# A change to a kernel

A Trainium2 kernel in raw Bass. Each change is traced through the code before it is run; then its result is given, and at the end why.

## The inputs

From the reference program:

~~~python
D_MODEL = 1024
BATCH = 1
SEQ = 256
DEPTH = 2
N_MIXERS = 2
N_SB_LAYERS = (DEPTH + 1) // 2
N_MLA_LAYERS = DEPTH // 2
Q_BLOCK = 128
EPS = 1e-6
SB_HEADS = 16
SB_HEAD_DIM = D_MODEL // SB_HEADS
MLA_HEADS = 16
MLA_Q_LORA = 256
MLA_KV_LORA = 128
MLA_NOPE_DIM = 64
MLA_ROPE_DIM = 32
MLA_V_DIM = 64
ROPE_THETA = 10000.0
D_FF = 2816
FFN_RESIDUAL_WEIGHT = 0.5
N_NORMS_PER_LAYER = 6
N_A_LAYERS = DEPTH // 2
N_B_LAYERS = DEPTH - N_A_LAYERS
M_HEADS = 4
M_DV = D_MODEL // M_HEADS
M_DK = M_DV // 2
M_CHUNK = 64
GATE_CAP = 15.0
M_QK_W = M_HEADS * M_DK
M_V_W = M_HEADS * M_DV
M_IN_COLS = 2 * M_QK_W + 2 * M_V_W + 2 * M_HEADS
M_SPLITS = [M_QK_W, 2 * M_QK_W, 2 * M_QK_W + M_V_W, 2 * M_QK_W + 2 * M_V_W, 2 * M_QK_W + 2 * M_V_W + M_HEADS]
A_HEAD_DIM = 64
A_Q_HEADS = D_MODEL // A_HEAD_DIM
A_KV_HEADS = 4
A_GROUP = A_Q_HEADS // A_KV_HEADS
WINDOW = 128
ROPE_DIM = A_HEAD_DIM // 4
ROPE_THETA_2 = 500000.0
D_FF_2 = 4 * D_MODEL
PLE_DIM = 256
LN_EPS = 1e-5
def setup_inputs(seed=0):
    out = dict(first_inputs(seed))
    for name, value in second_inputs(seed + 1).items():
        if name != "x":
            out[name + "_2"] = value
    return out
def setup_inputs(seed=0):
    import zlib
    import numpy as np
    out = dict(_drawn_inputs(seed))
    spreads = {}
    factors = {'a_b_igate_2': 64.0,
     'a_head_norm_g_2': 36.907,
     'kv_b_2': 8.0,
     'b_b_q_2': 50.167,
     'b_sinks_2': 8.0,
     'b_b_o_2': 4.262,
     'ple_b_gate_2': 8.0}
    for name, (base, spread) in spreads.items():
        noise = np.random.default_rng([zlib.crc32(name.encode()), seed]).standard_normal(out[name].shape)
        drawn = base * np.exp(spread * noise) if base else spread * noise
        out[name] = __import__('jax').numpy.asarray(drawn.astype(out[name].dtype))
    for name, factor in factors.items():
        out[name] = (out[name] * factor).astype(out[name].dtype)
    return out
~~~

## The kernel

This version passes the check below. Parts that the changes do not touch are left out, as marked.

~~~python
from contextlib import ExitStack
import numpy as np
import concourse.bass as bass
from concourse import mybir
F32 = mybir.dt.float32
F32R = mybir.dt.float32r
I32 = mybir.dt.int32
ALU = mybir.AluOpType
ACT = mybir.ActivationFunctionType
AX = mybir.AxisListType
P = 128
S = 256
T = S // P
D = 1024
KD = D // P
BANK = 512
RAW = 2
RING = 4
UNIT = 2048
GW = 256
FF = 2816
FG = FF // GW
# ... lines 23 to 26 left out
HEADS = 16
HD = 64
PAIRS = HEADS // 2
QB = 3 * P
# ... lines 31 to 34 left out
KV_HEADS = 4
# ... lines 36 to 61 left out
def build(nc, a, out):
    ctx = ExitStack()
    with ctx:
# ... lines 65 to 70 left out
        xTh = sb("turned_high", [P, KD, S], F32R)
        xTl = sb("turned_low", [P, KD, S], F32R)
        raw = sb("weights_raw", [P, RAW, UNIT])
        whi = sb("weights_high", [P, RING, UNIT], F32R)
        wlo = sb("weights_low", [P, RING, UNIT], F32R)
        hTh = sb("hidden_high", [P, 3, 2, S], F32R)
        hTl = sb("hidden_low", [P, 3, 2, S], F32R)
        hid = sb("hidden", [P, 3, BANK])
# ... lines 79 to 85 left out
        work = sb("work", [P, 13312])
# ... lines 87 to 104 left out
        acc = ctx.enter_context(nc.psum_tensor("acc", [P, T, D], F32))
        wk = ctx.enter_context(nc.psum_tensor("wk", [P, 4, BANK], F32))
# ... lines 107 to 109 left out
        unit_done = sem("unit_done")
        x_loaded = [sem(f"x_loaded_{t}") for t in range(T)]
        result = sem("result_ready")
# ... lines 113 to 133 left out
        hidden_high = sem("hidden_high_ready")
# ... lines 135 to 145 left out
        masks_ready = sem("masks_ready")
# ... lines 147 to 150 left out
        sbs = {n: sem("sb_" + n) for n in (
# ... lines 152 to 156 left out
        def col_units(w):
            return w.rearrange("(k p) (g n) -> g p k n", p=P, n=GW)
        def row_units(w):
            return w.rearrange("(g k p) n -> g p k n", p=P, k=2)
        def quarter_units(w):
            return w.rearrange("(h k p) (c n) -> h c p k n", p=P, k=4, n=BANK)
# ... lines 163 to 172 left out
        VECTORS = [(v, s, j) for s, name in enumerate(STAGES)
                   for j, v in enumerate(row_vectors(name, STAGES[:s].count(name)))]
        plan, at = [], 0
# ... lines 176 to 179 left out
        def slot(tensor, u, k):
            return tensor[:, u % tensor.shape[1], :].rearrange("p (k n) -> p k n", k=k)
        NARROW = {}
        for name, U, _ in plan:
# ... lines 184 to 187 left out
        def part(tensor, u):
# ... lines 189 to 191 left out
            return slot(tensor, u, k)[:, :, 0:n]
        def ffn_units(U, r):
            return U + max(3 * r - 1, 0), U + max(3 * r, 1), U + 3 * r + 1
        def mlp_up_unit(U, r):
            return U + (r if r < 2 else 2 * r - 2)
        def mlp_down_unit(U, r):
            return U + min(2 * r + 3, r + MG)
# ... lines 199 to 205 stand in the diff
        mla_v = work[:, 11264:13312].rearrange("p (t d) -> p t d", t=T)
        swa_q = work[:, 0:2048].rearrange("p (t h w) -> p t h w", t=T, h=HEADS)
        swa_kv = work[:, 2048:3072].rearrange("p (t n) -> p t n", t=T)
        swa_qT = work[0:HD, 3072:7168].rearrange("p (h s) -> p h s", s=S)
        swa_kT = work[0:HD, 7168:8192].rearrange("p (h s) -> p h s", s=S)
        ml_q = work[:, 0:1024].rearrange("p (h s) -> p h s", s=S)
        ml_k = work[:, 1024:2048].rearrange("p (h s) -> p h s", s=S)
        ml_v = work[:, 2048:4096].rearrange("p (t d) -> p t d", t=T)
        ml_gate = work[:, 4096:6144].rearrange("p (t d) -> p t d", t=T)
        ml_scores = work[:, 6144:7680].rearrange("p (h n) -> p h n", n=QB)
        ml_decay = work[:, 7680:9216].rearrange("p (h n) -> p h n", n=QB)
# ... lines 217 to 226 left out
        ml = {n: sem("mlstm_" + n) for n in (
            "consts", "bias_loaded", "o_kept", "gated", "biased", "tanh", "abs", "log", "gates_ready", "gates_turned",
            "m_ready", "floor_ready", "cols_turned", "spread", "cols_kept", "bounded", "decay_ready", "q_kept", "k_kept",
            "v_kept", "scores_ready", "weights_ready", "out_ready", "var_ready", "dev_ready")}
# ... lines 231 to 234 left out
        NMAX, SUMS, RECIP, SINKX, SMALL = range(5)
        ATT = ("rows_kept_v", "roped", "roped_v", "k_copied", "fill_ready", "fill_a", "fill_v", "v_kept", "scores_ready",
               "max_ready", "probs_ready", "probs_turned", "probs_kept", "out_ready", "sum_read", "sink_exp",
               "squares", "c_rows", "c_turned", "c_high", "c_kept")
        mla_s = {n: sem("mla_" + n) for n in ATT + ("in_ready", "q_rows", "v_first")}
        swa_s = {n: sem("swa_" + n) for n in ATT}
# ... lines 241 to 246 stand in the diff
            size = T * heads * n
            prods = [work[:, at + j * size:at + (j + 1) * size]
                     .rearrange("p (t h n) -> p t h n", t=T, h=heads) for j in range(4)]
            x1, x2 = rows[:, :, :, 0:n], rows[:, :, :, n:2 * n]
            for t in tiles:
                c = cos[:, t, :].unsqueeze(1).broadcast_to([P, heads, n])
                s_ = sin[:, t, :].unsqueeze(1).broadcast_to([P, heads, n])
                for dst, src, by in ((0, x1, c), (1, x2, s_), (2, x2, c), (3, x1, s_)):
                    last = E.tensor_tensor(prods[dst][:, t], src[:, t], by, ALU.mult)
                    if not (t == tiles[-1] and dst == 3):
                        order.count(last)
            order.link(last)
            for t in tiles:
                last = E.tensor_tensor(x1[:, t], prods[0][:, t], prods[1][:, t], ALU.subtract)
                order.count(last)
                last = E.tensor_tensor(x2[:, t], prods[2][:, t], prods[3][:, t], ALU.add)
# ... lines 263 to 268 left out
        def diagonal(ap):
            return ap.rearrange("p (b n) -> p b n", n=P)[:, 0:3:2, :]
        @block.sync
        def _(sp):
            def load(u, src, k, n):
                if u >= RAW:
                    sp.wait_ge(unit_ready, u - RAW + 1)
                sp.dma_start(slot(raw, u, k)[:, :, 0:n], src).then_inc(landed[u % RAW], 16)
            def ffn(U, l, f):
                w_in, w_out = ffn_in[l][f], ffn_out[l][f]
# ... lines 279 to 292 left out
            def quarters(U, w, col=0, halves=2):
                w = quarter_units(w[:, col:col + halves * BANK])
                for c in range(halves):
                    for h in range(2):
                        load(U + 2 * c + h, w[h, c], 4, BANK)
# ... lines 298 to 302 left out
            def columns(U, w, col, n):
                w = col_units(w[:, col:col + n * GW])
                for j in range(n):
                    load(U + j, w[j], 8, GW)
            for t in range(T):
                sp.dma_start(x[:, t, :], x_d[:, t, :]).then_inc(x_loaded[t], 16)
            sp.dma_start(gain_rows[0:12 * KD, :], g.rearrange("l n (k p) -> (l n k) p", p=P)).then_inc(gains_loaded, 16)
            sp.dma_start(gain_rows[12 * KD:12 * KD + 2, :],
                         a["mla_q_norm"].rearrange("l (k p) -> (l k) p", p=P)).then_inc(gains_loaded, 16)
            sp.dma_start(gain_rows[12 * KD + 2:NG, :], a["mla_kv_norm"]).then_inc(gains_loaded, 16)
            for t in range(2):
                sp.dma_start(pos_i[2 * t:2 * t + 2, :], a[("positions", "positions_2")[t]].rearrange(
                    "b (t p) -> (b t) p", p=P)).then_inc(pos_loaded, 16)
            for s, (name, U, n) in enumerate(plan):
                if name == "ffn":
                    ffn(U, n // 2, n % 2)
# ... lines 319 to 326 stand in the diff
                        load(U + h, w_in[h * BANK:(h + 1) * BANK, :].rearrange("(k p) n -> p k n", p=P), 4, MLA_IN)
                    w_uq = w_uq.rearrange("(k p) n -> p k n", p=P)
                    load(U + 2, w_uq[:, :, 0:D], 2, D)
                    load(U + 3, w_uq[:, :, D:D + BANK], 2, BANK)
                    load(U + 4, w_ukv.rearrange("(k p) n -> p k n", p=P), 1, UNIT)
                    by_rows(U + 5, a["mla_w_out"][0])
                if name == "mlstm":
                    w_in = a["a_w_in_2"][0]
                    quarters(U, w_in, 2 * D)
                    load(U + 4, w_in[:, 3 * D:3 * D + 2 * M_HEADS].rearrange("(k p) n -> p k n", p=P), 8, 2 * M_HEADS)
# ... lines 337 to 343 left out
                if name == "ple":
                    if s > 1:
                        sp.wait_ge(x_ready, T * (s - 1))
                    sp.dma_start(ple_rows, a["p_2"][n].rearrange("b (t p) n -> p (b t) n", p=P)).then_inc(p_loaded, 16)
# ... lines 348 to 351 left out
            for t in range(T):
                sp.wait_ge(x_ready, T * (len(STAGES) - 1) + t + 1)
                sp.dma_start(out_d[:, t, :], x[:, t, :]).then_inc(out_stored, 16)
            sp.wait_ge(out_stored, 16 * T)
        @block.gpsimd
        def _(pool):
# ... lines 358 to 367 left out
            nc.gpsimd.affine_select(out=neg_tri[:, :], in_=neg_tri[:, :], compare_op=ALU.is_ge, fill=0.0,
                                    base=0, pattern=[[-1, P]], channel_multiplier=1).then_inc(masks_ready, 1)
            nc.gpsimd.affine_select(out=later[:, :], in_=later[:, :], compare_op=ALU.is_gt, fill=0.0,
                                    base=0, pattern=[[1, P]], channel_multiplier=-1).then_inc(masks_ready, 1)
            for col, theta, width in ((0, 10000.0, ROPE), (16, 500000.0, ROPE2)):
                for j, f in enumerate(inverse_frequencies(theta, width)):
                    ins = nc.gpsimd.memset(inv_freq[:, col + j:col + j + 1], float(f))
                    ins.then_inc(freq_ready, 1)
# ... lines 376 to 388 left out
            def mla_stage():
                pool.wait_ge(trig_ready, 1)
                pool.wait_ge(mla_s["c_kept"], 8)
                pool.dma_start(mla_kT[NOPE:MLA_W, 1:HEADS, :],
                               mla_kT[NOPE:MLA_W, 0:1, :].broadcast_to([ROPE, HEADS - 1, S])).then_inc(mla_s["k_copied"], 16)
# ... lines 394 to 396 left out
            def mlstm_stage(s, nv):
# ... lines 398 to 408 left out
                for t in range(T):
                    pool.wait_ge(ml["o_kept"], t + 1)
                    nc.gpsimd.tensor_tensor(ml_gate[:, t, :], ml_gate[:, t, :], vec[:, nv % 3, :],
                                            ALU.mult).then_inc(ml["gated"], 1)
            def swa_stage():
# ... lines 414 to 419 left out
                rope(nc.gpsimd, order, swa_q[:, :, 8:HEADS, 0:ROPE2], sin2, cos2, ROPE2 // 2, 8192).then_inc(swa_s["roped"], 1)
            def vectors(upto):
                while sent[0] < min(upto, len(VECTORS)):
                    n = sent[0]
                    if n >= 3:
                        _, s, j = VECTORS[n - 3]
# ... lines 426 to 429 left out
                    v = VECTORS[n][0]
                    pool.dma_start(vec[:, n % 3, 0:v.shape[0]], v.partition_broadcast(P)).then_inc(vec_loaded[n % 3], 16)
                    sent[0] += 1
# ... lines 433 to 439 stand in the diff
            order = Chain(pool, pool_order)
            sent, used = [0], 0
            for s, (name, U, n) in enumerate(plan):
# ... lines 443 to 454 left out
        def _(pe):
            def wait_unit(u):
                pe.wait_ge(unit_ready, u + 1)
            def product(dst, left, right, first, last):
                (lh, ll), (rh, rl) = left, right
                nc.tensor.matmul(dst, lh, rh, start=first, stop=False)
                nc.tensor.matmul(dst, lh, rl, start=False, stop=False)
                return nc.tensor.matmul(dst, ll, rh, start=False, stop=last)
# ... lines 463 to 472 left out
            def turn_half(name, c):
                for t in range(T):
                    pe.wait_ge(mixed, MIXED_AT[name] + T * c + t + 1)
                    for k in range(4 * c, 4 * c + 4):
                        at = (k % 2) * S + t * P
# ... lines 478 to 493 left out
            def wait_turned(k, t):
                if fresh[t] is not None and k % 2 == 0:
                    pe.wait_ge(turned_kept, KD * fresh[t] + 4 * t + k // 2 + 1)
                if mix_fresh[0] is not None and k % 2 == 0:
                    pe.wait_ge(mix_kept, KD // 2 * mix_fresh[0] + k // 2 + 1)
                if k >= KD - 2:
                    fresh[t] = mix_fresh[0] = None
            def half_up(u, h, bank):
                wh, wl = slot(whi, u, 8), slot(wlo, u, 8)
# ... lines 503 to 507 left out
            def group_up(u, bank):
                wait_unit(u)
                half_up(u, 0, bank)
                half_up(u, 1, bank).then_inc(unit_done, 1)
            def group_rows(u, t, col):
                wh, wl = slot(whi, u, 8), slot(wlo, u, 8)
# ... lines 514 to 534 left out
            def down_tile(u, b, t, first, last):
                wh, wl = slot(whi, u, 2), slot(wlo, u, 2)
# ... lines 537 to 561 left out
            def row_tile(u, dst, k0, t, n):
                wh, wl = slot(whi, u, 4), slot(wlo, u, 4)
# ... lines 564 to 569 left out
            def row_product(U, dst, halves=2, n=BANK, last=False, turn_second=None):
                for c in range(halves):
                    u = U + 2 * c
                    if c == 0 and turn_second is not None:
                        open_rows(u, lambda j, t: row_tile(u + j, dst(t, 0), 4 * j, t, n), turn_second)
                    elif last and c == halves - 1:
                        for t in range(T):
                            for h in range(2):
                                if t == 0:
                                    wait_unit(u + h)
                                mm = row_tile(u + h, dst(t, c), 4 * h, t, n)
                                if t == T - 1:
                                    mm.then_inc(unit_done, 1)
                            if t == 0:
                                mm.then_inc(result, 1)
                    else:
                        for h in range(2):
                            wait_unit(u + h)
                            for t in range(T):
                                mm = row_tile(u + h, dst(t, c), 4 * h, t, n)
                            mm.then_inc(unit_done, 1)
            def out_product(U, name, o):
# ... lines 592 to 599 left out
                for t in range(T):
# ... lines 601 to 606 left out
                    if t == 0:
                        mm.then_inc(result, 1)
            def ffn(U, H, turn_second, between):
# ... lines 610 to 618 left out
                for r in range(2, FG):
                    gate, up, _ = ffn_units(U, r)
# ... lines 621 to 625 left out
            def mlp(U, H, turn_second, n):
# ... lines 627 to 633 left out
                for r in range(2, MG):
                    if r > 2:
                        group_up(mlp_up_unit(U, r), r % 3)
# ... lines 637 to 640 left out
                    for t in range(T):
                        mm = nc.tensor.transpose(wk[:, 3, k * S + t * P:k * S + (t + 1) * P],
                                                 ple_rows[:, t, k * P:(k + 1) * P], ident[:, :])
                mm.then_inc(ple_s["turned"], 1)
# ... lines 645 to 691 stand in the diff
                    if i == 0:
                        pe.wait_ge(sm["roped"], 2)
                    for b in range(2):
                        if i:
                            pe.wait_ge(sm["fill_v" if b else "fill_a"], 4)
                        for e in range(2):
                            for t in range(T):
                                at = BANK + e * S + t * P
                                mm = nc.tensor.transpose(acc[0:HD, b, at:at + P], swa_q[:, t, 8 + 4 * i + 2 * b + e, :],
                                                         ident[:, :])
                        mm.then_inc(sm["fill_ready"], 1)
                def scores(h):
                    s = wk[:, h % 2, :]
                    if h >= 2:
                        pe.wait_ge(sm["max_ready"], h - 1)
                    if late and h >= 8 and h % 2 == 0:
                        pe.wait_ge(sm["fill_v" if h % 4 else "fill_a"], 4 + (h >= 12))
                    nc.tensor.matmul(s[:, 0:P], qT[:, h, 0:P], kT(h)[:, 0:P], start=True, stop=True)
                    nc.tensor.matmul(s[:, P:QB], qT[:, h, P:S], kT(h), start=True, stop=True).then_inc(sm["scores_ready"], 1)
# ... lines 711 to 718 left out
                def values(h):
                    pe.wait_ge(sm["probs_kept"], h + 1)
                    if name == "mla" and h == 0:
                        pe.wait_ge(sm["v_kept"], 2)
                    if late and h == 8:
                        pe.wait_ge(sm["fill_a"], 5)
                        pe.wait_ge(sm["fill_v"], 5)
                    c = slice(h * HD, (h + 1) * HD)
                    p = probs_T[:, h % 2, :]
                    nc.tensor.matmul(acc[:, 0, c], p[:, 0:P], v(h, 0), start=True, stop=True)
                    nc.tensor.matmul(acc[:, 1, c], p[:, P:S], v(h, 0), start=True, stop=False)
                    nc.tensor.matmul(acc[:, 1, c], p[:, S:QB], v(h, 1), start=False, stop=True).then_inc(sm["out_ready"], 1)
# ... lines 731 to 748 left out
            def mla_stage(U, turn_second):
# ... lines 750 to 755 left out
                def q_tile(u, t, dsts):
                    wait_unit(u)
                    wh, wl = slot(whi, u, 2), slot(wlo, u, 2)
# ... lines 759 to 787 left out
                wh, wl = whi[:, u % RING, :], wlo[:, u % RING, :]
# ... lines 789 to 796 left out
                def v_tile(t):
                    wh, wl = slot(whi, u, HEADS), slot(wlo, u, HEADS)
# ... lines 799 to 823 left out
            def mlstm_stage(U, turn_second):
# ... lines 825 to 827 left out
                wh, wl = slot(whi, u, 8), slot(wlo, u, 8)
# ... lines 829 to 864 left out
                def scores(h):
                    z, q, k = wk[:, h, :], ml_q[:, h, :], ml_k[:, h, :]
                    nc.tensor.matmul(z[:, 0:S], k[:, 0:P], q, start=True, stop=True)
                    nc.tensor.matmul(z[:, S:QB], k[:, P:S], q[:, P:S], start=True, stop=True).then_inc(ml["scores_ready"], 1)
# ... lines 869 to 967 left out
        def _(act):
            chain = Chain(act, act_chain)
            A = nc.scalar.activation
# ... lines 971 to 976 left out
            def split_to(u):
                while next_unit[0] < min(u, TOTAL):
                    split(next_unit[0])
                    next_unit[0] += 1
# ... lines 981 to 986 left out
            def keep_turned(m, gain, t):
                r = slice(t * P, (t + 1) * P)
                for b in range(KD // 2):
# ... lines 990 to 993 left out
                    else:
                        for k in (2 * b, 2 * b + 1):
                            ins = A(xTh[:, k, r], wk[:, b, t * S + (k % 2) * P:t * S + (k % 2 + 1) * P], ACT.Copy,
# ... lines 997 to 1040 left out
            def leave_ple(n, U, m):
                act.preload_act_table_set("sigmoid_and_others")
                split_to(U + 2)
                for t in range(T):
                    act.wait_ge(ple_s["biased"], T * n + t + 1)
                    A(xn[:, t, :], xn[:, t, :], ACT.Sigmoid).then_inc(ple_s["gate"], 1)
# ... lines 1047 to 1050 left out
            def hidden_step(h, back, bank, buffer, func, unit, splits, last):
# ... lines 1052 to 1054 left out
                A(hid[:, buffer, :], wk[:, bank, :], func).then_inc(act_ready, 1)
                split(splits[0])
                act.wait_ge(hidden_made, h + 1)
                A(hTh[:, buffer].rearrange("p k s -> p (k s)"), hid[:, buffer, :], ACT.Copy).then_inc(hidden_high, 1)
                for u in splits[1:]:
                    split(u)
            def open_hidden(U, H, F, func, r):
# ... lines 1062 to 1065 left out
                if r == 1:
                    A(hid[:, 0, :].rearrange("p (t n) -> p t n", t=T), acc[:, :, 0:GW], func).then_inc(act_ready, 1)
                else:
                    for t in range(T):
                        A(hid[:, t, :], acc[:, t, 0:BANK], func).then_inc(act_ready, 1)
                split(U + 4)
                split(U + 5)
                for j in range(r):
                    act.wait_ge(hidden_turned, F + j + 1)
                    A(hTh[:, j].rearrange("p k s -> p (k s)"), wk[:, j, :], ACT.Copy).then_inc(hidden_high, 1)
            def ffn(U, H, F):
                open_hidden(U, H, F, ACT.Silu, 1)
                for r in range(1, FG):
                    gate = ffn_units(U, r)[0]
                    last = r == FG - 1
                    hidden_step(H + r, 2, 2 * (r % 2), r % 2, ACT.Silu, gate,
                                range(gate + 4, gate + (6 if last else 7)), last)
                next_unit[0] = U + 3 * FG + 2
            def mlp(U, H, F, n):
                open_hidden(U, H, F, ACT.Relu, 2)
                for r in range(2, MG):
                    up = mlp_up_unit(U, r)
                    hidden_step(H + r, 3, r % 3, r % 3, ACT.Relu, up, (up + 4, up + 5), False)
                next_unit[0] = U + 2 * MG + 2
                act.wait_ge(ple_s["turned"], n + 1)
# ... lines 1091 to 1123 stand in the diff
                        act.wait_ge(sm["fill_ready"], f - first + 1)
                        j = f - fills[0]
                        A(dst[0:width, 2 * j:2 * j + 2, :], wk[0:width, (f + shift) % 4, :].rearrange(
                            "p (e s) -> p e s", e=2), ACT.Copy).then_inc(sm["fill_a"], 1)
            def attention(name, o, sm, sink):
                def keep_probs(h):
                    act.wait_ge(sm["probs_turned"], h + 1)
                    if h >= 2:
                        act.wait_ge(sm["out_ready"], h - 1)
                    A(probs_T[:, h % 2, :], wk[:, 2 + h % 2, 0:QB], ACT.Copy).then_inc(sm["probs_kept"], 1)
                act.preload_act_table_set("natural_log_exp_and_others")
                for h in range(HEADS):
                    act.wait_ge(sm["max_ready"], h + 1)
                    for t, c in ((0, slice(0, P)), (1, slice(P, QB))):
                        e, at = hid[:, h % 3, c], 2 * h + t
                        ins = A(e, e, ACT.Exp, bias=att_stat[:, NMAX, at:at + 1], accum_out=att_stat[:, SUMS, at:at + 1])
                    ins.then_inc(sm["probs_ready"], 1)
                    if h:
                        keep_probs(h - 1)
                    if sink and h in (5, 6):
                        act.wait_ge(sm["fill_ready"], 2 * h - 3)
                        A(swa_qT[:, 4 * h - 12:4 * h - 10, :], acc[0:HD, 0, BANK:D].rearrange("p (e s) -> p e s", e=2),
                          ACT.Copy).then_inc(sm["fill_a"], 1)
                    if h == HEADS - 2:
                        keep_mixed(name, o, range(2))
                    if sink and h in (8, HEADS - 1):
                        c = slice(0, HEADS) if h == 8 else slice(HEADS, 2 * HEADS)
                        act.wait_ge(sm["sum_read"], (h + 1) // 8)
                        A(att_stat[:, SMALL, c], att_stat[:, SINKX, c], ACT.Exp).then_inc(sm["sink_exp"], 1)
                keep_probs(HEADS - 1)
            def mla_stage(U, o):
# ... lines 1155 to 1163 left out
                def keep_c(t):
                    r = slice(t * P, (t + 1) * P)
                    act.wait_ge(mla_s["c_turned"], t + 1)
                    for k, src in enumerate((wk[:, 0, t * P:(t + 1) * P], wk[:, 0, S + t * P:S + (t + 1) * P], wk[:, 1, r])):
                        ins = A(xTh[:, k, r], src, ACT.Copy, scale=gain_cols[:, 96 + k:97 + k])
                        if k:
                            ins.then_inc(mla_s["c_high"], 1)
# ... lines 1171 to 1176 left out
                A(work[:, D:D + BANK], wk[:, 2, :], ACT.Copy).then_inc(mla_s["fill_a"], 1)
# ... lines 1178 to 1264 left out
        def _(dve):
# ... lines 1266 to 1271 left out
            def split_to(u):
                while next_unit[0] < min(u, TOTAL):
                    split(next_unit[0])
                    next_unit[0] += 1
            def keep_turned(m, gain, t):
                r = slice(t * P, (t + 1) * P)
                for b in range(KD // 2):
# ... lines 1279 to 1282 left out
                    else:
                        for k in (2 * b, 2 * b + 1):
                            ins = V.scalar_tensor_tensor(xTl[:, k, r], wk[:, b, t * S + (k % 2) * P:t * S + (k % 2 + 1) * P],
# ... lines 1286 to 1343 left out
            def hidden_step(h, bank, buffer, unit, splits):
# ... lines 1345 to 1348 left out
                V.tensor_tensor(e, e, wk[:, bank, :], ALU.mult).then_inc(hidden_made, 1)
# ... lines 1350 to 1357 left out
            def open_hidden(U, H, r):
                split(U + 3)
                dve.wait_ge(unit_done, U + 2)
                if r == 1:
                    dve.wait_ge(act_ready, H + 1)
                    e = hid[:, 0, :].rearrange("p (t n) -> p t n", t=T)
                    V.tensor_tensor(e, e, acc[:, :, GW:2 * GW], ALU.mult).then_inc(hidden_made, 1)
                else:
                    for t in range(T):
                        dve.wait_ge(act_ready, H + t + 1)
                        V.tensor_tensor(hid[:, t, :], hid[:, t, :], acc[:, t, 0:BANK], ALU.mult).then_inc(hidden_made, 1)
# ... lines 1369 to 1375 left out
            def ffn(U, H):
                open_hidden(U, H, 1)
                for r in range(1, FG):
                    gate, up, _ = ffn_units(U, r)
                    hidden_step(H + r, 2 * (r % 2) + 1, r % 2, up, range(gate + 4, gate + (6 if r == FG - 1 else 7)))
                next_unit[0] = U + 3 * FG + 2
            def mlp(U, H, n):
# ... lines 1383 to 1385 left out
                    hidden_step(H + r, r % 3, r % 3, up, (up + 4, up + 5))
                next_unit[0] = U + 2 * MG + 2
                dve.wait_ge(ple_s["high"], n + 1)
# ... lines 1389 to 1429 stand in the diff
                    if f % 2:
                        dve.wait_ge(sm["fill_ready"], f - first + 1)
                        j = f - fills[0]
                        V.tensor_copy(dst[0:width, 2 * j:2 * j + 2, :], wk[0:width, (f + shift) % 4, :].rearrange(
                            "p (e s) -> p e s", e=2)).then_inc(sm["fill_v"], 1)
            def attention(name, o, U, sm, scale, bias, sink, after_two):
                def maxima(h):
# ... lines 1437 to 1442 left out
                    ins = V.tensor_reduce(both[:, 0:1], e[:, 0:P], AX.X, ALU.max, negate=True)
                    if sink:
                        chain.count(ins)
                    ins = V.tensor_reduce(both[:, 1:2], e[:, P:QB], AX.X, ALU.max, negate=True)
                    if sink:
                        chain.link(ins)
                        ins = V.tensor_scalar(both, both, minus_sinks[:, h:h + 1], None, ALU.min)
                    ins.then_inc(sm["max_ready"], 1)
# ... lines 1451 to 1457 left out
                def outputs(c):
                    dve.wait_ge(sm["out_ready"], 8 * c + 8)
# ... lines 1460 to 1465 left out
                    for t in range(T):
                        ins = V.tensor_tensor(xn[:, t, c * BANK:(c + 1) * BANK].rearrange("p (h w) -> p h w", w=HD),
                                              acc[:, t, c * BANK:(c + 1) * BANK].rearrange("p (h w) -> p h w", w=HD),
                                              r[:, :, t:t + 1].broadcast_to([P, 8, HD]), ALU.mult)
                        ins.then_inc(mixed, 1)
# ... lines 1471 to 1527 left out
                    V.tensor_copy(mla_v[:, t, :], acc[:, t, :]).then_inc(mla_s["v_kept"], 1)
# ... lines 1529 to 1532 left out
            def mlstm_stage(U):
# ... lines 1534 to 1565 left out
                for t in range(T):
                    ins = V.tensor_copy(ml_v[:, t, :], acc[:, t, :])
# ... lines 1568 to 1780 left out
~~~

## The check

Each version is built for the chip and then run in the instruction-level simulator with its race detector on. The run must end, and the outputs must be finite and agree with the reference within bounds. A version can fail by a data race, a semaphore race, a deadlock, NaN or inf, wrong values, a read of memory that it has not written, or a refusal by the build. The simulator fills memory that was never written with NaN and refuses most reads of bytes that still belong to an earlier tile. The race detector takes semaphore waits and drains, with what follows from them, as order. Queue order serves between TensorE's matmuls and transposes, except in the row-tile case below; on another engine it does not order a compute instruction's write after an earlier compute instruction's read, whatever the distance. It also counts as data races, when nothing orders them, two engines on one PSUM bank and 32-partition quadrant, reads included; two matmuls from different row tiles of one tiling mode into one bank and quadrant; and two Pool instructions in which different Q7 cores both read or both write the same 16 partitions, the cores being counted from each operand's start partition. A wait on an engine's compute instruction covers its earlier compute instructions. Most reads of SBUF or PSUM bytes last written under another tensor's name are refused, padding included.

## Change 1, to the kernel above

~~~diff
--- before.py
+++ after.py
@@ -199,7 +199,8 @@
         sb_q = work[:, 0:2048].rearrange("p (j s) -> p j s", s=S)
         sb_k = work[:, 2048:4096].rearrange("p (j s) -> p j s", s=S)
         sb_v = work[:, 4096:6144].rearrange("p (t d) -> p t d", t=T)
-        sb_a = work[:, 6144:6144 + 3 * QB].rearrange("p (b n) -> p b n", b=3)
+        sb_a = work[:, 6144:6144 + 4 * QB].rearrange("p (b n) -> p b n", b=4)
+        sb_e = work[:, 7680:7680 + 4 * QB].rearrange("p (b n) -> p b n", b=4)
         mla_q = work[:, 0:3072].rearrange("p (t h w) -> p t h w", t=T, h=HEADS)
         mla_qT = work[0:MLA_W, 3072:7168].rearrange("p (h s) -> p h s", s=S)
         mla_kT = work[0:MLA_W, 7168:11264].rearrange("p (h s) -> p h s", s=S)
@@ -241,6 +242,12 @@
         p_loaded = sem("ple_rows_loaded")
         ple_s = {n: sem("ple_" + n) for n in ("turned", "high", "kept", "biased", "gate", "projected", "times")}
         ple_rows = work[:, 12800:13312].rearrange("p (t n) -> p t n", t=T)
+        def sb_out(j, r=slice(0, S)):
+            if j < 6:
+                return hTh[:, j // 2, j % 2, r], hTl[:, j // 2, j % 2, r]
+            return xTh[:, j, r], xTl[:, j, r]
+        def sb_rows(n):
+            return wk[:, n, :] if n < 2 else acc[:, n % 2, BANK:D]
         def rope(E, order, rows, sin, cos, n, at, tiles=range(T)):
             heads = rows.shape[2]
             shape = [P, T, heads, n]
@@ -319,8 +326,13 @@
                 if name == "sb":
                     w_in, w_out = a["sb_w_in"][0], a["sb_w_out"][0]
                     quarters(U, w_in, 2 * D)
-                    columns(U + 4, w_in, 0, 8)
-                    quarters(U + 12, w_out)
+                    qk = col_units(w_in[:, 0:2 * D])
+                    for j in range(4):
+                        load(U + 4 + 2 * j, qk[j], 8, GW)
+                        load(U + 5 + 2 * j, qk[4 + j], 8, GW)
+                    w_out = quarter_units(w_out)
+                    for j, (h, c) in enumerate(((0, 1), (0, 0), (1, 0), (1, 1))):
+                        load(U + 12 + j, w_out[h, c], 4, BANK)
                 if name == "mla":
                     w_in, w_uq, w_ukv = a["mla_w_in"][0], a["mla_w_uq"][0], a["mla_w_ukv"][0]
                     for h in range(2):
@@ -433,7 +445,7 @@
             def sb_stage():
                 for h in range(HEADS):
                     pool.wait_ge(sbs["raw_ready"], h + 1)
-                    d = diagonal(sb_a[:, h % 3, :])
+                    d = diagonal(sb_a[:, h % 4, :])
                     nc.gpsimd.affine_select(out=d, in_=d, compare_op=ALU.is_gt, fill=0.0, base=0,
                                             pattern=[[0, 2], [1, P]], channel_multiplier=-1,
                                             ).then_inc(sbs["weights_ready"], 1)
@@ -645,47 +657,93 @@
                 last_down(U + 2 * MG - 2, H + MG - 1, 3, MG - 2, lambda: None)
             def sb_stage(U, turn_second):
                 row_product(U, lambda t, c: acc[:, t, c * BANK:(c + 1) * BANK], turn_second=turn_second)
-                for j in range(8):
-                    if j >= 4:
-                        pe.wait_ge(sbs["q_kept"], j - 3)
-                    group_up(U + 4 + j, j % 4)
-                pe.wait_ge(sbs["k_kept"], 4)
-                pe.wait_ge(sbs["v_kept"], 1)
-                pe.wait_ge(masks_ready, 2)
-                def scores(h):
-                    r = slice(HD * (h % 2), HD * (h % 2) + HD)
-                    z, q, k = wk[:, h % 4, :], sb_q[r, h // 2, :], sb_k[r, h // 2, :]
-                    nc.tensor.matmul(z[:, 0:S], k[:, 0:P], q, start=True, stop=False, skip_group_check=True)
-                    nc.tensor.matmul(z[:, S:QB], k[:, P:S], q[:, P:S], start=False, stop=False,
-                                     skip_group_check=True).then_inc(sbs["z_ready"], 1)
+                def group(n, half):
+                    if half == 0:
+                        wait_unit(U + 4 + n)
+                        if n >= 4:
+                            pe.wait_ge(sbs["k_kept" if n % 2 else "q_kept"], n // 2)
+                    wh, wl = slot(whi, U + 4 + n, 8), slot(wlo, U + 4 + n, 8)
+                    c = slice(half * P, (half + 1) * P)
+                    for k in range(KD):
+                        mm = product(sb_rows(n)[:, half * S:(half + 1) * S], (wh[:, k, c], wl[:, k, c]),
+                                     (xTh[:, k, :], xTl[:, k, :]), k == 0, k == KD - 1)
+                    if half:
+                        mm.then_inc(unit_done, 1)
+                def out_tile(u, c, k0, t):
+                    wait_unit(u)
+                    wh, wl = slot(whi, u, 4), slot(wlo, u, 4)
+                    for k in range(4):
+                        mm = product(acc[:, t, c * BANK:(c + 1) * BANK], sb_out(k0 + k, slice(t * P, (t + 1) * P)),
+                                     (wh[:, k, :], wl[:, k, :]), k0 + k == 0, k0 + k == KD - 1)
+                    return mm
+                def scores(p):
+                    pe.wait_ge(sbs["q_kept"], p // 2 + 1)
+                    pe.wait_ge(sbs["k_kept"], p // 2 + 1)
+                    if p >= 2:
+                        pe.wait_ge(sbs["raw_ready"], 2 * p - 2)
+                    heads = [(wk[:, (2 * p + e) % 4, :], sb_q[HD * e:HD * e + HD, p, :], sb_k[HD * e:HD * e + HD, p, :])
+                             for e in range(2)]
+                    for z, q, k in heads:
+                        nc.tensor.matmul(z[:, 0:S], k[:, 0:P], q, start=True, stop=False, skip_group_check=True)
+                    for z, q, k in heads:
+                        nc.tensor.matmul(z[:, S:QB], k[:, P:S], q[:, P:S], start=False, stop=False,
+                                         skip_group_check=True).then_inc(sbs["z_ready"], 1)
                 def tails(h):
                     pe.wait_ge(sbs["softplus_ready"], h + 1)
-                    z, sp = wk[:, h % 4, :], hid[:, h % 3, :]
+                    z, sp = wk[:, h % 4, :], sb_e[:, h % 4, :]
                     nc.tensor.matmul(z[:, 0:S], neg_tri[:, :], sp[:, 0:S], start=False, stop=False, skip_group_check=True)
                     nc.tensor.matmul(z[:, P:S], neg_ones[:, :], sp[:, S:QB], start=False, stop=False, skip_group_check=True)
                     nc.tensor.matmul(z[:, S:QB], neg_tri[:, :], sp[:, S:QB], start=False, stop=True,
                                      skip_group_check=True).then_inc(sbs["logits_ready"], 1)
-                def values(h):
-                    j, b = h // 2, HD * (h % 2)
-                    pe.wait_ge(sbs["weights_ready"], h + 1)
-                    if j >= 2 and h % 2 == 0:
-                        pe.wait_ge(sbs["out_kept"], j - 1)
-                    o, w = acc[b:b + HD, j % 2, :], sb_a[:, h % 3, :]
-                    nc.tensor.matmul(o[:, 0:S], sb_v[:, 0, h * HD:(h + 1) * HD], w[:, 0:S], start=True, stop=False,
-                                     skip_group_check=True)
-                    nc.tensor.matmul(o[:, P:S], sb_v[:, 1, h * HD:(h + 1) * HD], w[:, S:QB], start=False, stop=True,
-                                     skip_group_check=True).then_inc(sbs["out_ready"], 1)
-                for step in range(HEADS + 5):
-                    if step < HEADS:
-                        if step >= 4:
-                            pe.wait_ge(sbs["raw_ready"], step - 3)
-                        scores(step)
-                    if 0 <= step - 3 < HEADS:
-                        tails(step - 3)
-                    if step >= 5:
-                        values(step - 5)
-                pe.wait_ge(sbs["out_kept"], PAIRS)
-                row_product(U + 12, lambda t, c: acc[:, t, c * BANK:(c + 1) * BANK], last=True)
+                def values(p):
+                    pe.wait_ge(sbs["weights_ready"], 2 * p + 2)
+                    if p >= 2:
+                        pe.wait_ge(sbs["out_kept"], p - 1)
+                    heads = [(acc[HD * e:HD * e + HD, p % 2, :], sb_a[:, (2 * p + e) % 4, :], (2 * p + e) * HD) for e in range(2)]
+                    for o, w, at in heads:
+                        nc.tensor.matmul(o[:, 0:S], sb_v[:, 0, at:at + HD], w[:, 0:S], start=True, stop=False,
+                                         skip_group_check=True)
+                    for o, w, at in heads:
+                        nc.tensor.matmul(o[:, P:S], sb_v[:, 1, at:at + HD], w[:, S:QB], start=False, stop=True,
+                                         skip_group_check=True).then_inc(sbs["out_ready"], 1)
+                halves = iter([(n, half) for n in range(8) for half in range(2)])
+                def groups(count):
+                    for _ in range(count):
+                        group(*next(halves))
+                groups(4)
+                pe.wait_ge(sbs["v_kept"], 1)
+                groups(1)
+                pe.wait_ge(masks_ready, 2)
+                behind = {0: 2, 1: 2, 2: 1, 3: 2, 4: 3}
+                for p in range(PAIRS):
+                    scores(p)
+                    if p == 5:
+                        groups(1)
+                    if p >= 1:
+                        tails(2 * p - 2)
+                        tails(2 * p - 1)
+                    if p >= 2:
+                        values(p - 2)
+                    groups(behind.get(p, 0))
+                    if p == 6:
+                        pe.wait_ge(sbs["out_kept"], PAIRS // 2)
+                        out_tile(U + 12, 1, 0, 0)
+                out_tile(U + 12, 1, 0, 1).then_inc(unit_done, 1)
+                tails(HEADS - 2)
+                tails(HEADS - 1)
+                values(PAIRS - 2)
+                values(PAIRS - 1)
+                for t in range(T):
+                    pe.wait_ge(sbs["out_kept"], PAIRS - 1 + t)
+                    mm = out_tile(U + 13, 0, 0, t)
+                mm.then_inc(unit_done, 1)
+                for t in range(T):
+                    for c in range(2):
+                        mm = out_tile(U + 14 + c, c, 4, t)
+                        if t == T - 1:
+                            mm.then_inc(unit_done, 1)
+                    if t == 0:
+                        mm.then_inc(result, 1)
             def attention(name, sm, qT, kT, v, between):
                 late = name == "swa"
                 def turn_late(i):
@@ -1091,33 +1149,40 @@
                 act.wait_ge(unit_done, mlp_down_unit(U, MG - 3) + 1)
                 A(hTh[:, 1].rearrange("p k s -> p (k s)"), wk[:, 3, :], ACT.Copy).then_inc(ple_s["high"], 1)
             def sb_stage(U):
-                for j in range(12):
-                    if j >= 8:
-                        act.wait_ge(unit_done, U + j + 1)
-                        A(sb_k[:, 2 * (j - 8):2 * (j - 7), :].rearrange("p j s -> p (j s)"), wk[:, j - 8, :],
-                          ACT.Copy).then_inc(sbs["k_kept"], 1)
-                    split_to(min(U + RING + j + 1, U + 16))
+                def keep_k(j):
+                    act.wait_ge(unit_done, U + 6 + 2 * j)
+                    A(sb_k[:, 2 * j:2 * j + 2, :].rearrange("p j s -> p (j s)"), sb_rows(2 * j + 1),
+                      ACT.Copy).then_inc(sbs["k_kept"], 1)
                 def logs(h):
                     act.wait_ge(sbs["abs_ready"], h + 1)
-                    e = hid[:, h % 3, 0:QB]
+                    e = sb_e[:, h % 4, :]
                     chain.link(A(e, e, ACT.Exp, scale=-1.0))
                     A(e, e, ACT.Ln, bias=1.0).then_inc(sbs["log_ready"], 1)
+                def weights(h):
+                    act.wait_ge(sbs["logits_ready"], h + 1)
+                    if h >= 4:
+                        act.wait_ge(sbs["out_ready"], h - 3)
+                    A(sb_a[:, h % 4, :], wk[:, h % 4, 0:QB], ACT.Exp).then_inc(sbs["raw_ready"], 1)
+                split_to(U + 7)
+                keep_k(0)
                 act.preload_act_table_set("natural_log_exp_and_others")
-                for step in range(HEADS + 6):
-                    h = step - 3
-                    if 0 <= h < HEADS:
-                        act.wait_ge(sbs["logits_ready"], h + 1)
-                        if h >= 3:
-                            act.wait_ge(sbs["out_ready"], h - 2)
-                        A(sb_a[:, h % 3, :], wk[:, h % 4, 0:QB], ACT.Exp).then_inc(sbs["raw_ready"], 1)
-                    if step < HEADS:
-                        logs(step)
-                    if step >= 7 and step % 2:
-                        pair_high((step - 7) // 2)
+                split_to(U + 8)
+                for p in range(PAIRS + 3):
+                    if p < PAIRS:
+                        logs(2 * p)
+                        logs(2 * p + 1)
+                    if 1 <= p <= PAIRS:
+                        weights(2 * p - 2)
+                        weights(2 * p - 1)
+                    if p in (1, 3, 5):
+                        keep_k((p + 1) // 2)
+                    split_to(U + 9 + min(p, 7))
+                    if p >= 2 and p - 2 < PAIRS:
+                        pair_high(p - 2)
                 split_to(U + 18)
             def pair_high(j):
                 act.wait_ge(sbs["out_ready"], 2 * j + 2)
-                A(xTh[:, j, :], acc[:, j % 2, 0:S], ACT.Copy).then_inc(sbs["out_high"], 1)
+                A(sb_out(j)[0], acc[:, j % 2, 0:S], ACT.Copy).then_inc(sbs["out_high"], 1)
             def keep_fills(sm, fills, first, dst, width, shift=0):
                 for f in fills:
                     if f % 2 == 0:
@@ -1389,41 +1454,46 @@
                 V.tensor_tensor(hTl[:, 1].rearrange("p k s -> p (k s)"), wk[:, 3, :],
                                 hTh[:, 1].rearrange("p k s -> p (k s)").bitcast(F32), ALU.subtract).then_inc(ple_s["kept"], 1)
             def sb_stage(U):
-                for j in range(12):
-                    if j == 3:
-                        dve.wait_ge(unit_done, U + 4)
-                        for t in range(T):
-                            ins = V.tensor_copy(sb_v[:, t, :], acc[:, t, :])
-                        ins.then_inc(sbs["v_kept"], 1)
-                    if 4 <= j < 8:
-                        dve.wait_ge(unit_done, U + j + 1)
-                        V.tensor_scalar(sb_q[:, 2 * (j - 4):2 * (j - 3), :].rearrange("p j s -> p (j s)"), wk[:, j - 4, :],
-                                        HD ** -0.5, None, ALU.mult).then_inc(sbs["q_kept"], 1)
-                    split_to(min(U + RING + j + 1, U + 16))
+                def keep_q(j):
+                    dve.wait_ge(unit_done, U + 5 + 2 * j)
+                    V.tensor_scalar(sb_q[:, 2 * j:2 * j + 2, :].rearrange("p j s -> p (j s)"), sb_rows(2 * j),
+                                    HD ** -0.5, None, ALU.mult).then_inc(sbs["q_kept"], 1)
                 def absolute(h):
                     dve.wait_ge(sbs["z_ready"], h + 1)
-                    if h >= 3:
-                        dve.wait_ge(sbs["logits_ready"], h - 2)
-                    V.tensor_scalar(hid[:, h % 3, 0:QB].bitcast(I32), wk[:, h % 4, 0:QB].bitcast(I32), 0x7fffffff, None,
+                    if h >= 4:
+                        dve.wait_ge(sbs["logits_ready"], h - 3)
+                    V.tensor_scalar(sb_e[:, h % 4, :].bitcast(I32), wk[:, h % 4, 0:QB].bitcast(I32), 0x7fffffff, None,
                                     ALU.bitwise_and).then_inc(sbs["abs_ready"], 1)
                 def softplus(h):
                     dve.wait_ge(sbs["log_ready"], h + 1)
-                    e = hid[:, h % 3, 0:QB]
+                    e = sb_e[:, h % 4, :]
                     chain.link(V.scalar_tensor_tensor(e, wk[:, h % 4, 0:QB], 0.0, e, ALU.max, ALU.add))
                     V.tensor_tensor(diagonal(e), diagonal(e), later[:, :].unsqueeze(1).broadcast_to([P, 2, P]),
                                     ALU.mult).then_inc(sbs["softplus_ready"], 1)
                 def pair_low(j):
                     dve.wait_ge(sbs["out_high"], j + 1)
-                    V.tensor_tensor(xTl[:, j, :], acc[:, j % 2, 0:S], xTh[:, j, :].bitcast(F32),
+                    V.tensor_tensor(sb_out(j)[1], acc[:, j % 2, 0:S], sb_out(j)[0].bitcast(F32),
                                     ALU.subtract).then_inc(sbs["out_kept"], 1)
+                split_to(U + 6)
+                dve.wait_ge(unit_done, U + 4)
+                for t in range(T):
+                    ins = V.tensor_copy(sb_v[:, t, :], acc[:, t, :])
+                ins.then_inc(sbs["v_kept"], 1)
+                split_to(U + 7)
+                keep_q(0)
                 dve.wait_ge(masks_ready, 2)
-                for step in range(HEADS + 6):
-                    if 0 <= step - 2 < HEADS:
-                        softplus(step - 2)
-                    if step < HEADS:
-                        absolute(step)
-                    if step >= 7 and step % 2:
-                        pair_low((step - 7) // 2)
+                split_to(U + 8)
+                for p in range(PAIRS + 3):
+                    if p < PAIRS:
+                        absolute(2 * p)
+                        absolute(2 * p + 1)
+                        softplus(2 * p)
+                        softplus(2 * p + 1)
+                    if p in (0, 2, 4):
+                        keep_q(p // 2 + 1)
+                    split_to(U + 9 + min(p, 7))
+                    if p >= 2 and p - 2 < PAIRS:
+                        pair_low(p - 2)
                 split_to(U + 18)
             def keep_fills(sm, fills, first, dst, width, shift=0):
                 for f in fills:
~~~

### Trace

**Step 1. The hunks in order.**
- Views: `sb_a` becomes 4 slots, work[6144:7680]; `sb_e` is new, work[7680:9216].
- Helpers: `sb_out(j)` is hTh/hTl for j<6 and xTh/xTl for 6, 7. `sb_rows(n)` is wk bank n for n<2, else the upper bank of acc[:, n%2].
- SP: q and k units alternate at U+4..U+11; the out units are (0,1),(0,0),(1,0),(1,1) at U+12..U+15.
- Pool: the slot is h%4.
- PE: halves of q/k products are woven between pairs of scores, tails and values; `out_tile` replaces `row_product`.
- ACT: `keep_k`, `logs`, `weights`, `pair_high` per pair, with splits spread out.
- DVE: `keep_q`, `absolute`, `softplus`, `pair_low` likewise; `hid` is no longer used here.

**Step 2. Views.** 4·384 = 1536, so 6144+1536 = 7680 and 7680+1536 = 9216, inside 13312 and clear of sb_v (4096:6144). `absolute` writes all 384 columns of its slot before `logs` reads them, and `z[:, 0:S]` plus `z[:, S:QB]` cover the bank columns it reads. All of it stays under the name `work`.

**Step 3. Unit contents.** `qk[j]` for 0..3 is q and `qk[4 + j]` is k, so n even is q group n/2 and n odd is k group n//2. `keep_q(j)` waits U+5+2j (n=2j finished); `keep_k(j)` waits U+6+2j (n=2j+1 finished). Out units: U+12 = (0,1) is used with c=1, k0=0; U+13 = (0,0) with c=0, k0=0; U+14 and U+15 with c=0, 1 and k0=4. All agree, and unit_done rises in unit order.

**Step 4. Do the halves add up?** 4+1, then 2+2+1+2+3 behind p=0..4, then one at p=5: 16. At the end of p=0 n=2 is complete and n=3 half done; p=1 ends with n4 half 0; p=2 completes n4; p=3 n5; p=4 n6 and n7 half 0; p=5 n7.

**Step 5. Upper acc banks.** Does n=2 overwrite V unread? `groups(4)` covers n=0,1 in wk banks 0 and 1 only; then `pe.wait_ge(sbs["v_kept"], 1)` precedes n=2. n=4 waits q_kept≥2 (the reader of n=2), n=5 k_kept≥2, n=6 q_kept≥3, n=7 k_kept≥3: each is the previous occupant's reader. `out_tile(U + 12, 1, 0, 0)` takes the bank of n=6 after scores(6) waited q_kept≥4; t=1 takes n=7's bank after k_kept≥4.

**Step 6. wk banks.** scores(0) uses banks 0 and 1 after q_kept≥1 and k_kept≥1, which are the reads of n=0 and n=1. scores(2) waits raw_ready≥2, heads 0 and 1; scores(7) waits raw_ready≥12, through head 11, which held banks 2 and 3. raw_ready follows logits, softplus and absolute of that head, so no DVE read remains.
The interleaved heads use row tiles 0 and 64. Could two row tiles meet in one bank? Bank parity equals head parity, so each bank sees one 64-row tile; the tails are full height and wait for softplus. Per bank, one start clears the bits and the second matmul overwrites columns S:QB, as the Trainium skill's PSUM page describes for clear bits.

**Step 7. values.** Both heads write bank acc[:, p%2, 0:BANK], in partitions 0:64 and 64:128. A start in one clears only its own quadrants, since the skill's zero region is bank × written quadrants. values(p) waits out_kept≥p-1, which is pair p-2 in the same bank. pair_high waits for both heads, and pair_low follows out_high, so ACT and DVE never share the bank at once.

**Step 8. sb_e and sb_a reuse.** `absolute(h)` from h=4 waits logits_ready≥h-3: head h-4's tails have read the slot, and through softplus_ready the DVE accesses are covered too. `weights(h)` from h=4 waits out_ready≥h-3: head h-4's values have read it, after Pool's select. These offsets fit four slots exactly.

**Step 9. hTh and xT as output store.** Does pair_high overwrite xT while a q/k group still reads it? Only j=6, 7 touch xT; pair_high(6) waits out_ready≥14, from values(6), issued after n7. Matmuls complete in program order, so the groups are finished. For j<6 the last readers of hTh/hTl are the preceding stage's matmuls, earlier on PE than out_ready. DVE's hTl write comes through out_high. out_tile U+12 reads pairs 0..3 after out_kept≥4; U+13 t=0 waits ≥7 (bank of pair 6 free) and t=1 ≥8; k0=4 tiles then read pairs 4..7. Shapes are [P,256] on both sides, dtype F32R as in xT.

**Step 10. Is there a cycle?** `split_to(U + 9 + min(p, 7))` makes unit U+8+p in trip p, for p≤7.
- p=0: DVE finishes softplus(1), keep_q(1) needs n=2, which PE does after scores(0). Unit U+8 needs n=0. PE's n3 half 0 needs U+7, split before the loop.
- p=1: PE tails 0, 1, then n3, then n4 half 0 with U+8 and q_kept≥2, both from DVE trip 0. ACT's weights 0, 1 need those tails; keep_k(1) needs n3, same PE trip.
- p=3: n5 needs U+9 (trip 1); values(1) needs weights from ACT trip 2; keep_k(2) then needs n5.
- p=4: scores needs q_kept≥3 (DVE trip 2), k_kept≥3 and raw≥6 (ACT trip 3). n6 and n7 need U+10 and U+11, from trips 2 and 3. values(2) needs out_kept≥1, DVE trip 2.
- p=5: n7 half 1 is issued before tails; ACT keep_k(3) then proceeds.
- p=6: out_kept≥4 is pair_low(3), DVE trip 5, after values(3) of PE trip 5; U+12 came in trip 4.
- Tail: tails 14, 15 need DVE trip 7. values(6) needs out_kept≥5, DVE trip 6; values(7) needs out_kept≥6, DVE trip 7, and ACT's p=8 weights, which wait out_ready≥12 (values(5), PE trip 7). pair_high(6), (7) follow in trips 8 and 9. split_to(U+18) needs U+13 done, which PE reaches after out_kept≥8.
No wait points forward.

**Step 11. Start of the stage.** ACT's split_to(U+7) needs unit_done≥U+3 at most, and DVE's split_to(U+6) needs U+2: V units only, with no dependence on the later keeps. The body of `split` and the turning waits in open_rows are left out; the V product still precedes every group, so the turned xT has been consumed through those waits.

**Step 12. Completion.** For t=0, banks 0 and 1 are final at `result`; PE then writes only t=1's banks. U+14 and U+15 are counted at t=1. Bank 1's partial sum from U+12 is continued by U+15 without start, and nothing starts there in between.

**Step 13. Weighing.** No fault turned up. The riskiest access is out_tile U+12 writing the upper acc banks and reading hTh in mid-loop; it is closed by scores(6)'s q_kept/k_kept≥4 and `pe.wait_ge(sbs["out_kept"], PAIRS // 2)`. The version is expected to pass; the residual doubt lies in lines left out.

Verdict before the run: it passes the check (chance of passing: 89 in 100).

### Result

The version passed the check. It also gave the right result on a Trainium2 chip.

## Why change 1 passed

A near version failed with a data race:

~~~text
RaceCondition: Single-core race (core 0)
READ(hidden_high) without proper synchronization with prior op WRITE(hidden_high) which is Activation instruction #156, but this READ is only synchronized with Activation instructions through #154.
Prior Instruction I-12059 : ACT Activation wait:S[sb_out_ready]>=8 out=[dt.float32r@hidden_high_set+768:[[1536, 128], [1, 256]]] in=[dt.float32@acc_set+1024:[[2048, 128], [1, 256]], 0, 1, 0] func=ActivationFunctionType.Copy  update:S[sb_out_high]++1
[cut]
~~~

From that version to this one:

~~~diff
--- before.py
+++ after.py
@@ -727,5 +727,5 @@
                     groups(behind.get(p, 0))
                     if p == 6:
-                        pe.wait_ge(sbs["q_kept"], 4)
+                        pe.wait_ge(sbs["out_kept"], PAIRS // 2)
                         out_tile(U + 12, 1, 0, 0)
                 out_tile(U + 12, 1, 0, 1).then_inc(unit_done, 1)
~~~

The weakest place is `out_tile(U + 12, 1, 0, 0)`, issued inside the loop at p=6. It reads `sb_out(0)` to `sb_out(3)`, which `pair_high` on ACT and `pair_low` on DVE write during the same loop. `pe.wait_ge(sbs["out_kept"], PAIRS // 2)` waits for 4, that is, pairs 0 to 3. `pair_low(3)` itself waits for `out_high`, so both hTh and hTl are covered.

The near version waited there for `sbs["q_kept"]` at 4, which `scores(6)` had already waited for, so it ordered nothing new. The latest pair wait on PE was then `out_kept`≥3 in `values(4)`: pairs 0 to 2. The message fits pair 3. Offset 768 in `hidden_high` is hTh[:, 1, 1], `sb_out_ready`>=8 is 2·3+2, and acc+1024 is acc[:, 1, 0:256]. The reader is not named; it is likely this tile's matmul at k=3. In ACT's trip 5 `pair_high(3)` comes after `weights(9)` and `keep_k(3)`, so PE's `raw_ready` and `k_kept` waits stop short of it.

The deciding rule, from the check and the message, is that a read on another engine needs a wait covering that write. The Trainium skill likewise says engines synchronize only through semaphores. The second tile, t=1, follows `values(5)`, which waits for 4 anyway.

The trace in hindsight. Step 9 decided it: "out_tile U+12 reads pairs 0..3 after out_kept≥4". Step 13 named the same access as the riskiest and quoted the line that the near version lacked. Recounted: the sixteen halves in step 4, the bank hand-overs in step 5, the four-slot offsets in step 8, and the trip numbers in step 10 all hold, with each split's ring predecessor finished in an earlier trip or before the loop. The pass settles the doubt over a cycle in the woven order. Step 11 rests on left-out lines, the body of `split` and the turning waits in `open_rows`, and says so.

To carry over. When a product is moved forward into the loop that produces its operand, count which index the consumer's last wait covers against the highest index it reads; a wait on another semaphore for a count that the engine had already waited for adds no order.
